# A change to a kernel

A Trainium2 kernel in raw Bass. Each change is traced through the code before it is run; then its result is given, and at the end why.

## The inputs

From the reference program:

~~~python
D_MODEL = 1024
BATCH = 1
SEQ = 1024
DEPTH = 2
DEC_BATCH = 8
DEC_SEQ = 1
PAST_LEN = 1024
PAGE_SIZE = 128
N_A = DEPTH // 2
N_B = DEPTH - N_A
M_HEADS = 4
M_DK = 128
M_DV = 256
M_CHUNK = 64
M_IN = 2 * M_HEADS * M_DK + 2 * M_HEADS * M_DV + 2 * M_HEADS
D_FF = 2816
CONV_W = 3
MLA_HEADS = 16
Q_LORA = 384
KV_LORA = 256
QK_NOPE = 64
QK_ROPE = 32
V_HEAD = 64
ROPE_THETA = 10000.0
Q_BLOCK = 128
ATT_SCALE = (QK_NOPE + QK_ROPE) ** -0.5
EPS = 1e-6
kernel_name = 'yoco_mlstm_mla_convffn_adaln_step'
~~~

## The kernel

This version passes the check below. Parts that the changes do not touch are left out, as marked.

~~~python
from contextlib import ExitStack, contextmanager
import concourse.bass as bass
from concourse import mybir
F32 = mybir.dt.float32
F32R = mybir.dt.float32r
I32 = mybir.dt.int32
ALU = mybir.AluOpType
ACT = mybir.ActivationFunctionType
AX = mybir.AxisListType
P = 128
D = 1024
KT = D // P
SEQ = 1024
NS = 8
NT = SEQ + NS
CH = NT // 3
NC9 = NS + 1
HEADS = 4
# ... lines 19 to 21 left out
EPS = 1e-6
MH = 16
KVL = 256
QL = 384
ATT_SCALE = float(64 + 32) ** -0.5
BIG = 1e30
SH1, SC1, GT1, SH2, SC2, GT2 = 0, 8, 16, 24, 32, 40
# ... lines 29 to 35 stand in the diff
FF_UNITS = 3 * NF
U_DKV = U_FF0 + FF_UNITS
U_DQ = U_DKV + 3
U_PAIR = U_DQ + 3
UPP = 6
U_FF1 = U_PAIR + 4 * UPP
NU = U_FF1 + FF_UNITS
T_N0 = 0
T_GATES = 1
T_COLS = 2
T_HEAD, TPH = 3, 22
T_N1 = T_HEAD + HEADS * TPH
T_FF0 = T_N1 + 1
TPF = 12
FF_FILLS = 4 + 10 * TPF + 8
T_N2 = T_FF0 + FF_FILLS
T_DKV = T_N2 + 1
T_CKN = T_DKV + 3
T_DQ = T_CKN + 1
T_QN = T_DQ + 3
T_PAIR, TPP, TP1 = T_QN + 1, 50, 21
T_SAMP = T_PAIR + 4 * TPP
TPS = 4
T_N3 = T_SAMP + NS * TPS
T_FF1 = T_N3 + 1
T_N4 = T_FF1 + FF_FILLS
# ... lines 62 to 65 left out
        self.eng, self.sem, self.base, self.k, self.i, self.per = eng, sem, 0, 0, None, 0
    def done(self, ins):
        ins.then_inc(self.sem, 1)
        self.k += 1
    def sync(self):
        at = self.base + self.k
        self.eng.wait_ge(self.sem, at if self.i is None else self.i * self.per + at)
    def link(self, ins):
        self.done(ins)
        self.sync()
# ... lines 76 to 78 left out
        self.k, self.per = 0, per
# ... lines 80 to 88 left out
def program(nc, t, ctx):
    def sb(name, shape, dt=F32, scope=ctx):
        return scope.enter_context(nc.sbuf_tensor(name, shape, dt))
    def sem(name):
        return ctx.enter_context(nc.semaphore(name))
    ps = ctx.enter_context(nc.psum_tensor("ps", [P, 8, 512], F32))
# ... lines 95 to 98 left out
    def flat(T, n, off=0):
        o = 1536 * (T % 2) + off
        return psf[:, o:o + n]
    START, LIMIT = 16512, 229344
    class Region:
        def __init__(self, at):
            self.at = at
        def __call__(self, name, shape, dt=F32):
            n = 4
            for d in shape[1:]:
                n *= d
            n = (n + 31) // 32 * 32
            out = nc.alloc_sbuf_tensor_at(name, shape, dt, offset=self.at)
            self.at += n
            assert self.at <= LIMIT, (name, self.at, LIMIT)
            return out
    R = Region(START)
# ... lines 116 to 119 left out
    araw = [R(f"ada_raw{j}", [P, KT, P]) for j in range(2)]
    mod = R("mod", [P, NMOD, NC9])
    b_ada = R("b_ada", [P, NMOD])
    sc = R("silu_c", [P, KT, NC9])
    amul = R("norm_mul", [P, KT, NC9])
    gn = R("norm_gain", [P, 6, KT])
    gf = R("final_gain", [P, KT])
# ... lines 127 to 133 stand in the diff
    hnh_m, hnl_m = R("hn_head_m", [P, KT, NT], F32R), R("hn_rest_m", [P, KT, NT], F32R)
    o_nbuf = R.at
# ... lines 136 to 139 left out
    R.at = o_pair
    oh, ol = R("o_head", [P, 2, NT], F32R), R("o_rest", [P, 2, NT], F32R)
    squares = Region(o_pair)("h_squares", [P, NCK, DV])
    o_hs = R.at
# ... lines 144 to 156 left out
    sd, sh, sq2 = R("s_den", [P, 2, NS]), R("s_h", [P, 2, NS]), R("s_sq", [P, 2, NS])
# ... lines 158 to 164 stand in the diff
    Q = Region(o_hs)
    t3 = Q("gate_cols", [96, SEQ])
    rows = Q("gate_rows", [HEADS, 3, NT])
# ... lines 168 to 181 left out
    B0 = dict(hnh=hnh_m, hnl=hnl_m, acc=acc_m, rstd=rstd_m,
              sq=nbuf_m[:, 0:2048].rearrange("p (j n) -> p j n", j=2),
              xr=nbuf_m[:, 0:2048].rearrange("p (j n) -> p j n", j=2),
              hf=nbuf_m[:, 2048:4096].rearrange("p (j n) -> p j n", j=2))
    R = Region(LIMIT - 2 * 4 * KT * P)
# ... lines 187 to 199 stand in the diff
        d["cw"], d["cwl"] = R(f"conv_w{n}", [P, NF, 4]), R(f"conv_w_now{n}", [P, 2, 4])
        d["cb"], d["cbl"] = R(f"conv_buf{n}", [P, NF, 2, NS]), R(f"conv_buf_now{n}", [P, 2, 2, NS])
        d["co"], d["keep"] = R(f"conv_out{n}", [P, NF, 10]), R(f"conv_keep{n}", [P, 2, 10])
        d["cv"], d["sil"] = nbuf[:, 0:NT], nbuf[:, NT:2 * NT]
# ... lines 204 to 212 stand in the diff
    L["cos"], L["sin"] = R("cos", [P, NT]), R("sin", [P, NT])
# ... lines 214 to 216 left out
    o_L = R.at
    hn_L = [R("hn_head_l", [P, KT, NT], F32R)]
    hn_L.append(R("hn_rest_l", [P, KT, NT], F32R))
# ... lines 220 to 226 stand in the diff
    L["ta0"], L["tb0"] = L["sqt"], nbuf_l[:, 0:NT]
    BL = dict(hnh=hn_L[0], hnl=hn_L[1], acc=acc_l, rstd=rstd_l,
              sq=nbuf_l[:, 0:2048].rearrange("p (j n) -> p j n", j=2),
              xr=nbuf_l[:, 0:2048].rearrange("p (j n) -> p j n", j=2),
# ... lines 231 to 237 stand in the diff
    N["amask"] = R("causal_mask", [P, P])
    N["nm"], N["rs"], N["ri"] = R("neg_max", [P, 2]), R("row_sum", [P, 4]), R("row_inv", [P, 2])
    o_att = R.at
# ... lines 241 to 247 left out
    R = Region(o_att)
# ... lines 249 to 259 left out
    Z["nm"], Z["rs"], Z["ri"] = R("z_neg_max", [MH, 1]), R("z_sum", [MH, 1]), R("z_inv", [MH, 1])
# ... lines 261 to 267 stand in the diff
    x_loaded = sem("x_loaded")
    ones_ready = sem("ones_ready")
# ... lines 270 to 278 left out
    conv_loaded = sem("conv_loaded")
# ... lines 280 to 285 stand in the diff
    full = sem("full")
# ... lines 287 to 296 stand in the diff
    hn_ready = sem("hn_ready")
# ... lines 298 to 351 left out
    a_loaded = [sem("a_loaded0"), sem("a_loaded1")]
    free = [sem("free0"), sem("free1")]
# ... lines 354 to 356 left out
    A = Steps(nc.scalar, act_step)
    def fl(eng, T, i=0, tper=0):
        eng.wait_ge(full, T + 1 + i * tper)
    def ev(eng, T, i=0, tper=0):
        eng.wait_ge(free[T % 2], T // 2 + 1 + i * (tper // 2))
    def take(T, i=0, tper=0):
        if not (isinstance(i, int) and T // 2 + i * (tper // 2) == 0):
            nc.tensor.wait_ge(free[T % 2], T // 2 + i * (tper // 2))
    def load_unit(u, i=0, per=0, n=KT):
        if not (isinstance(i, int) and u + i * per < 2):
            nc.sync.wait_ge(w_split, u - 1 + i * per)
        at = u + i * per
        nc.sync.dma_start(raw[u % 2][:, 0:n, :], t["w_units"][bass.ds(at, 1), :, 0:n, :]
                          .rearrange("a p k c -> p (a k) c")).then_inc(w_loaded[u % 2], 16)
    def split_unit(u, i, per, free_fill, tper, n=KT):
# ... lines 372 to 375 left out
        pool.tensor_tensor(hi[s][:, 0:n, :], raw[u % 2][:, 0:n, :],
                           ones[:, :].unsqueeze(1).to_broadcast([P, n, P]), ALU.mult).then_inc(w_head, 1)
        pool.wait_ge(w_head, u + 1 + i * per)
        pool.tensor_tensor(lo[s][:, 0:n, :], raw[u % 2][:, 0:n, :], hi[s][:, 0:n, :].bitcast(F32),
                           ALU.subtract).then_inc(w_split, 1)
    def ring(u):
        return (u % 2) if u < U_FF0 else (u - U_FF0) % 3
    def load_ada(u, i=0, per=0):
        if not (isinstance(i, int) and u + i * per < 2):
            nc.sync.wait_ge(a_used, u - 1 + i * per)
# ... lines 386 to 408 stand in the diff
            for c, (a, b) in enumerate(cols):
                mm = nc.tensor.matmul(out(c), w, v[:, a:b], start=(first and p_ == 0),
# ... lines 411 to 413 left out
    def pe_up(u, i, per, T, tper, xh, xl, wait_k=None):
        pe, s = nc.tensor, ring(u + per)
        pe.wait_ge(w_split, u + 1 + i * per)
        take(T, i, tper)
        for kt in range(KT):
            if wait_k is not None:
                pe.wait_ge(hn_ready, wait_k + kt)
# ... lines 421 to 431 left out
    def dve_add_down(T, i, tper, gate, tmp):
        dve = nc.vector
        for m in range(KT):
# ... lines 435 to 441 left out
            dve.scalar_tensor_tensor(x[:, m, 2 * CH:SEQ], v[:, 2, 0:SEQ - 2 * CH], g,
                                     x[:, m, 2 * CH:SEQ], ALU.mult, ALU.add).then_inc(x_done, 1)
            dve.tensor_tensor(tmp[:, m, :], v[:, 2, SEQ - 2 * CH:CH], mod[:, gate + m, 1:NC9],
                              ALU.mult).then_inc(free[(T + m) % 2], 1)
        ev(dve, T + KT - 1, i, tper)
        dve.tensor_tensor(x[:, :, SEQ:NT], x[:, :, SEQ:NT], tmp[:, :, :], ALU.add)\
           .then_inc(x_done, 1)
    def act_squares(n, x_final, B):
# ... lines 450 to 456 stand in the diff
        x_final(KT)
        act.activation(nsm[:, :, :], x[:, :, SEQ:NT], ACT.Square).then_inc(sq_ready, 1)
    def x_in(k):
# ... lines 460 to 528 stand in the diff
                                  hnh[:, k - 1, 0:SEQ].bitcast(F32), ALU.subtract)\
                   .then_inc(hn_ready, 1)
    def act_norm_out(n, shift_tile, B, used=None):
# ... lines 532 to 534 left out
        for k in range(KT):
            act.wait_ge(xr_ready, 8 * n + k + 1)
            if k >= 2:
                act.wait_ge(hn_ready, 9 * n + k)
            act.activation(B["hf"][:, k % 2, :], B["xr"][:, k % 2, :], ACT.Identity,
                           bias=mod[:, shift_tile + k, 0:1], scale=amul[:, k, 0:1])\
               .then_inc(xr_used, 1)
            act.wait_ge(xr_used, 8 * n + k + 1)
            act.activation(B["hnh"][:, k, 0:SEQ], B["hf"][:, k % 2, :], ACT.Copy).then_inc(hf_ready, 1)
    def ff_units():
# ... lines 545 to 566 stand in the diff
            split_unit(U + k, 0, 0, last if k < 3 else T, 0)
        with nc.gpsimd.Fori(1, 11) as i:
            for k in range(6):
# ... lines 570 to 576 stand in the diff
            for g in range(2):
# ... lines 578 to 584 stand in the diff
            pe_down([U2, U2 + 1], i, per, T2, tper, [(hh[:, f, :], hl[:, f, :]) for f in range(2)])
        with pe.Fori(1, 11) as i:
# ... lines 587 to 594 stand in the diff
    def conv_tile(S_dve, F, f, i, T, tper, hbase):
# ... lines 596 to 604 left out
        S_dve.done(dve.tensor_copy(F["keep"][:, f, 0:2], a[:, SEQ:SEQ + 2]))
        S_dve.link(dve.tensor_copy(F["keep"][:, f, 2:10], a[:, 2 + SEQ:]))
# ... lines 607 to 612 left out
        dve.scalar_tensor_tensor(cv[:, SEQ:NT], F["cbl"][:, f, 0, :], w(0), cv[:, SEQ:NT],
                                 ALU.mult, ALU.add).then_inc(cv_ready, 1)
        fl(dve, T + 1, i, tper)
        dve.wait_ge(sil_ready, hbase + 2 * i + f + 1)
        dve.tensor_tensor(ht[:, f, :].rearrange("p (c n) -> p c n", n=CH),
                          si[:, :].rearrange("p (c n) -> p c n", n=CH), slot(T + 1),
                          ALU.mult).then_inc(free[(T + 1) % 2], 1)
    def rest_of_h(F, f, i, hbase):
        nc.vector.wait_ge(hh_ready, hbase + 2 * i + f + 1)
        nc.vector.tensor_tensor(F["hl"][:, f, :], F["htmp"][:, f, :], F["hh"][:, f, :].bitcast(F32),
                                ALU.subtract).then_inc(h_ready, 1)
    def dve_ffn(S, n, layer, T, F, gate, ada):
        dve = nc.vector
# ... lines 626 to 647 stand in the diff
    def act_ffn(n, layer, T, F):
# ... lines 649 to 671 left out
    def sp_mlstm(M):
# ... lines 673 to 697 left out
        def units(h, ks):
            for k in ks:
# ... lines 700 to 711 stand in the diff
        rest_of_head(0)
        with sp.Fori(1, HEADS) as h:
# ... lines 714 to 719 left out
        sp.wait_ge(head_free, HEADS)
        head_outs(HEADS - 1)
        sp.wait_ge(head_out, 64 * HEADS)
# ... lines 723 to 787 left out
    def pe_mlstm(M):
        pe = nc.tensor
        hnh, hnl = M["hnh"], M["hnl"]
# ... lines 791 to 795 left out
        mm.then_inc(full, 1)
        qT, kT, vT, va, p_, wk, qw, ca, hs = (M[n] for n in ("qT", "kT", "vT", "va", "p", "wk", "qw", "caug", "hs"))
        ck = lambda a, c: a[:, c * P:(c + 1) * P]
        with pe.Fori(0, HEADS) as h:
# ... lines 800 to 805 stand in the diff
                for c in range(NCK):
                    mm = pe.transpose(flat(T(k), P, c * P), ck(src, c), ident[:, :])
                mm.then_inc(full, 1)
# ... lines 809 to 812 left out
            mm.then_inc(full, 1)
            take(T(8), h, TPH)
# ... lines 815 to 820 stand in the diff
                    bb = 4 * g + b
                    mm = pe.matmul(flat(T(8), DV, b * DV), ident[0:NS, bb:bb + 1].to_broadcast([NS, P]),
# ... lines 823 to 836 left out
            mm.then_inc(full, 1)
# ... lines 838 to 845 stand in the diff
                pe.matmul(H, ck(p_, c), va[:, c, :], start=True, stop=False)
                pe.wait_ge(c_upd, 1 + c + 8 * h)
                pe.matmul(flat(T(9), DV + 1, 1024), wk[:, c, :], va[:, c, :], start=True, stop=True)\
# ... lines 849 to 857 stand in the diff
# ... lines 858 to 860 left out
                mm.then_inc(full, 1)
# ... lines 862 to 864 left out
    def act_mlstm(M):
        act = nc.scalar
        act_rows(M)
        with A.loop(0, HEADS, M["act_per"]) as h:
# ... lines 869 to 880 left out
            for c in range(NCK):
                ins = act.activation(M["wk"][:, c, :], flat(T(4), P, c * P), ACT.Copy,
                                     scale=M["colh"][:, 1, c:c + 1])
# ... lines 884 to 917 left out
    def dve_mlstm(S, M):
# ... lines 919 to 921 left out
        with S.loop(0, HEADS, M["dve_per"]) as h:
# ... lines 923 to 944 left out
            for j in range(2):
                fl(dve, T(5 + j), h, TPH)
                dve.tensor_copy(M["va"][:, :, j * P:(j + 1) * P],
                                flat(T(5 + j), SEQ).rearrange("p (c n) -> p c n", n=P))\
                   .then_inc(free[T(5 + j) % 2], 1)
            fl(dve, T(7), h, TPH)
            dve.wait_ge(decay_ready, 1 + h)
            dve.tensor_tensor(M["p"][:, :], flat(T(7), SEQ), M["dm"][:, :, :].rearrange("p c n -> p (c n)"),
# ... lines 953 to 958 stand in the diff
# ... lines 959 to 978 left out
            fl(dve, T(8), h, TPH)
            dve.tensor_scalar(M["sv"][:, 0, :], flat(T(8), NS, 1024 + 64), 1.0 / DV, EPS, ALU.mult, ALU.add)\
# ... lines 981 to 987 stand in the diff
# ... lines 988 to 992 left out
# ... lines 993 to 999 stand in the diff
            S.link(dve.reciprocal(hd[:, 1, :], hd[:, 0, :]))
# ... lines 1001 to 1008 left out
            dve.tensor_tensor(hs[:, :, 0:DV], hs[:, :, 0:DV],
                              hd[:, 0, :].unsqueeze(2).to_broadcast([P, NCK, DV]), ALU.mult)\
# ... lines 1011 to 1016 stand in the diff
# ... lines 1017 to 1019 left out
                dve.scalar_tensor_tensor(of[:, j, 0:SEQ], flat(T(12 + j), SEQ), M["ghl"][:, j:j + 1],
                                         M["so"][:, j, 0:SEQ], ALU.mult, ALU.mult)\
                   .then_inc(free[T(12 + j) % 2], 1)
# ... lines 1023 to 1025 left out
            for j in range(2):
                dve.wait_ge(oh_ready, j + 1 + 2 * h)
# ... lines 1028 to 1033 stand in the diff
    NG = len(GROUPS)
    def pool_mla():
# ... lines 1036 to 1040 left out
        used = [2, 3, 23, 24, 49, 49]
# ... lines 1042 to 1045 left out
    def sp_mla():
# ... lines 1047 to 1050 left out
        with nc.sync.Fori(0, 4) as i:
            for k in range(UPP):
                load_unit(U_PAIR + k, i, UPP, 2 if k in (1, 3) else KT)
# ... lines 1054 to 1069 stand in the diff
        if tiles == 3:
# ... lines 1071 to 1078 stand in the diff
        for k in range(tiles):
            dve.wait_ge(lat_head, first + k + 1)
# ... lines 1081 to 1093 stand in the diff
    def dve_latent(S, B, L):
        dve = nc.vector
        T = T_DKV + 2
# ... lines 1097 to 1100 left out
        dve.tensor_tensor(c3(tb[64:96, :]), slot(T)[96:128], c3(sin[96:128, :]), ALU.mult)\
           .then_inc(free[T % 2], 1)
        ev(dve, T)
# ... lines 1104 to 1115 stand in the diff
        ckh, ckl, cqh, cql = L["ckh"], L["ckl"], L["cqh"], L["cql"]
# ... lines 1117 to 1421 left out
    def dve_samples(S, Z, L, N):
# ... lines 1423 to 1460 left out
            S.done(dve.tensor_copy(Z["at"][r, :, :], v[r, :, e, :]))
        S.sync()
        dve.sem_inc(z_dve, 1)
        dve.wait_ge(a_used, NMOD + KT)
        S.link(dve.tensor_tensor(nsm[:, :, :], ps[:, 6, 0:KT * NS].rearrange("p (k b) -> p k b", b=NS),
                                 mod[:, MODL + GT1:MODL + GT1 + KT, 1:NC9], ALU.mult))
        dve.tensor_tensor(x[:, :, SEQ:NT], x[:, :, SEQ:NT], nsm[:, :, :], ALU.add).then_inc(x_done, 1)
    block = ctx.enter_context(nc.Block())
    @block.sync
    def _(sp):
        for dst, name in ((sc, "c"), (b_ada, "b_ada"), (gn, "gains"), (ident, "ident"), (cmask, "cmask"),
                          (reset, "reset"), (gf, "g_final"), (gh, "g_head"), (bg, "b_gates"), (m0, "state_m")):
# ... lines 1473 to 1482 stand in the diff
                sp_mla()
# ... lines 1484 to 1490 stand in the diff
            if l == 0:
# ... lines 1492 to 1498 left out
        sp.wait_ge(out_done, 16 * 8)
# ... lines 1500 to 1529 stand in the diff
        act.dma_start(N["amask"][:, :], t["amask"]).then_inc(tables_in, 16)
        act.wait_ge(out_done, 16 * 6)
# ... lines 1532 to 1577 stand in the diff
        dve.wait_ge(tables_in, 48)
# ... lines 1579 to 1591 stand in the diff
# ... lines 1592 to 1594 left out
def kernel(**a):
# ... lines 1596 to 1601 left out
    tr = _np.transpose
    def up(w):
        return tr(w.reshape(8, 128, -1, 128), (2, 1, 0, 3))
# ... lines 1605 to 1612 left out
    units = [up(wg)]
# ... lines 1614 to 1632 left out
    w_o = down(a["w_o"][0])
    for i in range(4):
        for pp in range(2):
# ... lines 1636 to 1643 left out
            uv[0, :, 0:2] = tr(wuv[:, :, hs].reshape(2, 128, 128), (1, 0, 2))
# ... lines 1645 to 1651 stand in the diff
    row = _np.arange(128)
# ... lines 1653 to 1705 left out
~~~

## The check

Each version is built for the chip and then run in the instruction-level simulator with its race detector on. The run must end, and the outputs must be finite and agree with the reference within bounds. A version can fail by a data race, a semaphore race, a deadlock, NaN or inf, wrong values, a read of memory that it has not written, or a refusal by the build. The simulator fills memory that was never written with NaN and refuses most reads of bytes that still belong to an earlier tile. The race detector takes semaphore waits and drains, with what follows from them, as order. Queue order serves between TensorE's matmuls and transposes, except in the row-tile case below; on another engine it does not order a compute instruction's write after an earlier compute instruction's read, whatever the distance. It also counts as data races, when nothing orders them, two engines on one PSUM bank and 32-partition quadrant, reads included; two matmuls from different row tiles of one tiling mode into one bank and quadrant; and two Pool instructions in which different Q7 cores both read or both write the same 16 partitions, the cores being counted from each operand's start partition. A wait on an engine's compute instruction covers its earlier compute instructions. Most reads of SBUF or PSUM bytes last written under another tensor's name are refused, padding included.

## Change 1, to the kernel above

~~~diff
--- before.py
+++ after.py
@@ -29,7 +29,8 @@
 MODL = 48
 SHKV, SCKV = 96, 104
 NMOD = 112
-ADA_HEAD, ADA_FF = 6, 6
+G_HEAD, GPH = 4, 3
+G_FF = G_HEAD + GPH * HEADS
 U_GATES = 0
 U_HEAD, UPH = 1, 8
 U_FF0 = U_HEAD + HEADS * UPH
@@ -127,7 +128,7 @@
     ident = R("ident", [P, P])
     ones = R("ones", [P, P])
     nsm = R("norm_samples", [P, KT, NS])
-    var, dev, inv = R("var", [P, 9]), R("dev", [P, 9]), R("inv", [P, 9])
+    eps = R("eps", [P, 1])
     tmp = R("x_samples_add", [P, KT, NS])
     BASE = R.at
     R = Region(BASE)
@@ -158,7 +159,8 @@
     sv, hv, hd = R("s_var", [P, 2, NS]), R("h_var", [P, 3, NCK]), R("h_den", [P, 2, NCK])
     gh, ghl = R("g_head", [P, HEADS, 2]), R("g_head_now", [P, 2])
     bg, m0, mp = R("b_gates", [HEADS, 2]), R("m_old", [HEADS, NS]), R("m_prev", [HEADS, NCK])
-    acc_m = Region(o_hs)("norm_acc_m", [P, 1152])
+    ada_rows = [R("ada_rows_m", [NC9, 2, 512])]
+    acc_m = Region(o_hs)("norm_acc_m", [P, NT])
     rstd_m = Region(o_bc)("rstd_m", [P, NT])
     Q = Region(o_pair)
     g_, li, lf, m_ = (Q(n, [HEADS, NT]) for n in ("gate_g", "gate_li", "gate_lf", "gate_m"))
@@ -187,13 +189,14 @@
     hi.append(R("w_hi2", [P, KT, P], F32R))
     lo.append(R("w_lo2", [P, KT, P], F32R))
     TOP = LIMIT - 2 * 4 * KT * P
+    ada_rows.append(Region(TOP - 4096)("ada_rows_f", [NC9, 2, 512]))
     def ffn_buffers(n):
         R = Region(BASE)
         d = {}
         d["hnh"], d["hnl"] = R(f"hn_head_f{n}", [P, KT, NT], F32R), R(f"hn_rest_f{n}", [P, KT, NT], F32R)
         nbuf = R(f"norm_buf_f{n}", [P, 4096])
         d["hh"], d["hl"] = R(f"h_head{n}", [P, 2, NT], F32R), R(f"h_rest{n}", [P, 2, NT], F32R)
-        d["acc"] = R(f"norm_acc_f{n}", [P, 1152])
+        d["acc"] = R(f"norm_acc_f{n}", [P, NT])
         d["aext"] = R(f"a_ext{n}", [P, 2, 2 + NT])
         d["rstd"] = R(f"rstd_f{n}", [P, NT])
         d["htmp"] = R(f"h_tmp{n}", [P, 2, NT])
@@ -204,9 +207,11 @@
         d["sq"] = d["xr"] = nbuf[:, 0:2048].rearrange("p (j n) -> p j n", j=2)
         d["hf"] = nbuf[:, 2048:4096].rearrange("p (j n) -> p j n", j=2)
         d["tmp"] = tmp
-        assert R.at <= TOP
+        assert R.at <= TOP - 4096
         return d
     F0, F1 = ffn_buffers(0), ffn_buffers(1)
+    R = Region(BASE)
+    B1 = dict(F0, sq=R("norm_squares_f0", [P, 2, SEQ]), acc=R("norm_sum_f0", [P, NT]))
     R = Region(BASE)
     L = {}
     L["ckh"], L["ckl"] = R("ck_head", [P, 2, NT], F32R), R("ck_rest", [P, 2, NT], F32R)
@@ -220,7 +225,7 @@
     nbuf_l = R("norm_buf_l", [P, 4 * NT])
     L["ckr"] = R("ck_raw", [P, 2, NT])
     L["sqt"] = nbuf_l[:, 3 * NT:4 * NT]
-    acc_l = R("norm_acc_l", [P, 1152])
+    acc_l = R("norm_acc_l", [P, NT])
     rstd_l = R("rstd_l", [P, NT])
     assert R.at <= TOP, (R.at, TOP)
     L["cqr"] = nbuf_l[:, 0:3 * NT].rearrange("p (j n) -> p j n", j=3)
@@ -231,7 +236,7 @@
               hf=nbuf_l[:, 2048:4096].rearrange("p (j n) -> p j n", j=2))
     R = Region(o_L)
     sq_l = R("norm_squares_l", [P, 2, SEQ])
-    B2 = dict(BL, sq=sq_l, acc=R("norm_sum_l", [P, 1152]))
+    B2 = dict(BL, sq=sq_l, acc=R("norm_sum_l", [P, NT]))
     R = Region(o_L)
     L["cqh"], L["cql"] = R("cq_head", [P, 3, NT], F32R), R("cq_rest", [P, 3, NT], F32R)
     N = dict(qsn=qsn, qsp=qsp, act_per=PER["act_n"], dve_per=PER["dve_n"])
@@ -261,7 +266,7 @@
     Z["ol"], Z["olT"] = R("o_latent", [MH, KVL]), R("o_latent_turned", [P, 2, MH, NS])
     Z["at"] = R("att_samples", [P, KT, NS])
     Z["dve_per"] = PER["dve_z"]
-    B3 = dict(F1, sq=R("norm_squares_f1", [P, 2, SEQ]))
+    B3 = dict(F1, sq=R("norm_squares_f1", [P, 2, SEQ]), acc=Region(BASE)("norm_sum_f1", [P, NT]))
     assert R.at <= TOP, (R.at, TOP)
     yb = Region(BASE)("y_tiles", [P, KT, NT])
     s_const = sem("s_const")
@@ -280,6 +285,8 @@
     w_split = sem("w_split")
     w_head = sem("w_head")
     a_used = sem("a_used")
+    a_rows = sem("a_rows")
+    a_turned = sem("a_turned")
     a_free = sem("a_free")
     act_step = sem("act_step")
     dve_step = sem("dve_step")
@@ -287,10 +294,6 @@
     sq_ready = sem("sq_ready")
     sq_used = sem("sq_used")
     ss_ready = sem("ss_ready")
-    ss_full = sem("ss_full")
-    var_ready = sem("var_ready")
-    dev_ready = sem("dev_ready")
-    inv_ready = sem("inv_ready")
     xr_ready = sem("xr_ready")
     xr_used = sem("xr_used")
     hf_ready = sem("hf_ready")
@@ -386,23 +389,34 @@
         at = u + i * per
         nc.sync.dma_start(araw[u % 2][:, :, :], t["ada_units"][bass.ds(at, 1)]
                           .rearrange("a p k c -> p (a k) c")).then_inc(a_loaded[u % 2], 16)
-    def pe_ada(u, n, i=0, per=0, batch=0, bper=0):
+    def pe_ada_units(g, parts, bank, i=0, per=0, before=None):
         pe = nc.tensor
-        if not (isinstance(i, int) and batch + i * bper == 0):
-            pe.wait_ge(a_free, batch + i * bper)
-        for k in range(n):
-            pe.wait_ge(a_loaded[(u + k) % 2], ((u + k) // 2 + 1) * 16 + i * (per // 2 * 16))
-            for kt in range(KT):
-                mm = pe.matmul(ps[:, 6, k * NC9:(k + 1) * NC9], araw[(u + k) % 2][:, kt, :],
-                               sc[:, kt, :], start=(kt == 0), stop=(kt == KT - 1))
+        if 0 in parts and before is not None:
+            pe.wait_ge(a_free, before + i * per)
+        for a in parts:
+            pe.wait_ge(a_loaded[a % 2], (2 * g + a // 2 + 1) * 16 + i * (per * 32))
+            for k in range(2):
+                mm = pe.matmul(ps[0:NC9, bank, :], sc[:, 2 * a + k, :],
+                               araw[a % 2][:, 4 * k:4 * k + 4, :].rearrange("p q c -> p (q c)"),
+                               start=(a + k == 0), stop=(a + k == 4 and a == 3))
             mm.then_inc(a_used, 1)
-    def dve_ada(u, n, i=0, per=0):
+    def dve_ada_rows(g, bank, i=0, per=0):
+        nc.vector.wait_ge(a_used, 4 * g + 4 + i * (per * 4))
+        nc.vector.tensor_copy(ada_rows[g >= G_FF - 1][:, bank - 6, :], ps[0:NC9, bank, :]).then_inc(a_rows, 1)
+    def pe_ada_turn(g, bank, i=0, per=0):
+        pe = nc.tensor
+        pe.wait_ge(a_rows, g + 1 + i * per)
+        for k in range(4):
+            mm = pe.matmul(ps[:, bank, k * NC9:(k + 1) * NC9], ada_rows[g >= G_FF - 1][:, bank - 6, k * P:(k + 1) * P],
+                           ident[0:NC9, 0:NC9], start=True, stop=True)
+        mm.then_inc(a_turned, 1)
+    def dve_ada(g, bank, i=0, per=0):
         dve = nc.vector
-        dve.wait_ge(a_used, u + n + i * per)
-        at = u + i * per
-        dve.tensor_tensor(mod[:, bass.ds(at, n), :],
-                          ps[:, 6, 0:n * NC9].rearrange("p (n c) -> p n c", c=NC9),
-                          b_ada[:, bass.ds(at, n)].unsqueeze(2).to_broadcast([P, n, NC9]),
+        dve.wait_ge(a_turned, g + 1 + i * per)
+        at = 4 * g + i * (4 * per)
+        dve.tensor_tensor(mod[:, bass.ds(at, 4), :],
+                          ps[:, bank, 0:4 * NC9].rearrange("p (n c) -> p n c", c=NC9),
+                          b_ada[:, bass.ds(at, 4)].unsqueeze(2).to_broadcast([P, 4, NC9]),
                           ALU.add).then_inc(a_free, 1)
     def products(out, wh, wl, xh, xl, cols, first, last):
         for p_, (w, v) in enumerate(((wh, xh), (wh, xl), (wl, xh))):
@@ -450,7 +464,7 @@
         act = nc.scalar
         for k in range(KT):
             x_final(k)
-            used = 7 * n + (0 if k < 2 else max(1, k - 2))
+            used = 6 * n + (0 if k < 2 else max(1, k - 2))
             if used:
                 act.wait_ge(sq_used, used)
             act.activation(B["sq"][:, k % 2, :], x[:, k, 0:SEQ], ACT.Square).then_inc(sq_ready, 1)
@@ -460,69 +474,62 @@
         nc.scalar.wait_ge(x_loaded, 16 * KT)
     def x_added(xd):
         return lambda k: nc.scalar.wait_ge(x_done, xd + k + 1)
-    def dve_sum_squares(n, B):
-        dve = nc.vector
-        acc, sq = B["acc"], B["sq"]
-        dve.memset(acc[:, NT:], 0.0)
-        for k in range(1, KT):
-            dve.wait_ge(sq_ready, 9 * n + k + 1)
+    def pool_sum_squares(n, B):
+        pool, acc, sq = nc.gpsimd, B["acc"], B["sq"]
+        for k in range(1, KT - 1):
+            pool.wait_ge(sq_ready, 9 * n + k + 1)
             if k > 1:
-                dve.wait_ge(sq_used, 7 * n + k - 1)
-            dve.tensor_tensor(acc[:, 0:SEQ], sq[:, 0, :] if k == 1 else acc[:, 0:SEQ], sq[:, k % 2, :],
-                              ALU.add).then_inc(sq_used, 1)
-        dve.wait_ge(sq_ready, 9 * n + 9)
-        dve.tensor_reduce(acc[:, SEQ:NT], nsm[:, :, :].rearrange("p k s -> p s k"), AX.X, ALU.add)\
-           .then_inc(ss_ready, 1)
-    def pe_inverse(r, T, B):
+                pool.wait_ge(sq_used, 6 * n + k - 1)
+            pool.tensor_tensor(acc[:, 0:SEQ], sq[:, 0, :] if k == 1 else acc[:, 0:SEQ], sq[:, k % 2, :],
+                               ALU.add).then_inc(sq_used, 1)
+    def dve_sum_samples(n, B):
+        nc.vector.wait_ge(sq_ready, 9 * n + 9)
+        nc.vector.tensor_reduce(B["acc"][:, SEQ:NT], nsm[:, :, :].rearrange("p k s -> p s k"),
+                                AX.X, ALU.add).then_inc(ss_ready, 1)
+    SUMS = [(0, 512), (512, SEQ), (SEQ, NT)]
+    def pe_total(n, r, T, B):
         pe = nc.tensor
+        pe.wait_ge(sq_used, 6 * n + 6)
+        take(T)
+        for a, b in SUMS[:2]:
+            pe.matmul(flat(T, b - a, a), ones[:, :], B["acc"][:, a:b], start=True, stop=False)
+        pe.wait_ge(sq_ready, 9 * n + 8)
+        for a, b in SUMS[:2]:
+            pe.matmul(flat(T, b - a, a), ones[:, :], B["sq"][:, 1, a:b], start=False, stop=True)
         pe.wait_ge(ss_ready, r + 1)
-        for j in range(9):
-            mm = pe.matmul(ps[:, 7, j:j + 1], B["acc"][:, j * P:(j + 1) * P], ones[:, 0:1],
-                           start=True, stop=True)
-        mm.then_inc(ss_full, 1)
-        pe.wait_ge(inv_ready, r + 1)
-        take(T)
-        for j in range(9):
-            w = P if j < 8 else NS
-            mm = pe.matmul(flat(T, w, j * P), inv[:, j:j + 1].to_broadcast([P, P]), ident[:, 0:w],
-                           start=True, stop=True)
-        mm.then_inc(full, 1)
-    def dve_inverse(r, width):
-        dve = nc.vector
-        dve.wait_ge(ss_full, r + 1)
-        dve.tensor_scalar(var[:, :], ps[:, 7, 0:9], 1.0 / width, EPS, ALU.mult, ALU.add)\
-           .then_inc(var_ready, 1)
-        dve.wait_ge(dev_ready, r + 1)
-        dve.reciprocal(inv[:, :], dev[:, :]).then_inc(inv_ready, 1)
-    def act_inverse(r, T, dst):
+        pe.matmul(flat(T, NS, SEQ), ones[:, :], B["acc"][:, SEQ:NT], start=True, stop=True)\
+          .then_inc(full, 1)
+    def act_std(T, width, dst):
         act = nc.scalar
-        act.wait_ge(var_ready, r + 1)
-        act.activation(dev[:, :], var[:, :], ACT.Sqrt).then_inc(dev_ready, 1)
         fl(act, T)
-        act.activation(dst, flat(T, NT), ACT.Copy).then_inc(free[T % 2], 1)
-    def dve_norm_out(n, T, gain, scale_tile, shift_tile, B, S, used=None):
+        act.activation(dst, flat(T, NT), ACT.Sqrt, scale=1.0 / width, bias=eps[:, 0:1])\
+           .then_inc(free[T % 2], 1)
+    def dve_norm_out(n, T, gain, scale_tile, shift_tile, B, S, used=None, keep=False):
         dve = nc.vector
         hnh, hnl, xr, hf, rstd = B["hnh"], B["hnl"], B["xr"], B["hf"], B["rstd"]
         S.done(dve.scalar_tensor_tensor(amul[:, :, :], mod[:, scale_tile:scale_tile + KT, :], 1.0,
                                         gn[:, gain, :].unsqueeze(2).to_broadcast([P, KT, NC9]),
                                         ALU.add, ALU.mult))
-        ev(dve, T)
-        S.link(dve.tensor_tensor(nsm[:, :, :], x[:, :, SEQ:NT],
-                                 rstd[:, SEQ:NT].unsqueeze(1).to_broadcast([P, KT, NS]), ALU.mult))
-        S.link(dve.tensor_tensor(nsm[:, :, :], nsm[:, :, :], amul[:, :, 1:NC9], ALU.mult))
-        S.link(dve.tensor_tensor(nsm[:, :, :], nsm[:, :, :], mod[:, shift_tile:shift_tile + KT, 1:NC9],
-                                 ALU.add))
-        if used is not None:
-            fl(dve, used)
-        S.link(dve.tensor_copy(hnh[:, :, SEQ:NT], nsm[:, :, :]))
-        dve.tensor_tensor(hnl[:, :, SEQ:NT], nsm[:, :, :], hnh[:, :, SEQ:NT].bitcast(F32),
-                          ALU.subtract).then_inc(hn_ready, 1)
+        if not keep:
+            ev(dve, T)
+            S.link(dve.reciprocal(rstd[:, :], rstd[:, :]))
         for k in range(KT + 1):
             if k < KT:
                 if k >= 2 or n:
                     dve.wait_ge(xr_used, 8 * n + max(0, k - 1))
                 dve.tensor_tensor(xr[:, k % 2, :], x[:, k, 0:SEQ], rstd[:, 0:SEQ], ALU.mult)\
                    .then_inc(xr_ready, 1)
+            if k == 1:
+                S.link(dve.tensor_tensor(nsm[:, :, :], x[:, :, SEQ:NT],
+                                         rstd[:, SEQ:NT].unsqueeze(1).to_broadcast([P, KT, NS]), ALU.mult))
+                S.link(dve.tensor_tensor(nsm[:, :, :], nsm[:, :, :], amul[:, :, 1:NC9], ALU.mult))
+                S.link(dve.tensor_tensor(nsm[:, :, :], nsm[:, :, :],
+                                         mod[:, shift_tile:shift_tile + KT, 1:NC9], ALU.add))
+                if used is not None:
+                    fl(dve, used)
+                S.link(dve.tensor_copy(hnh[:, :, SEQ:NT], nsm[:, :, :]))
+                dve.tensor_tensor(hnl[:, :, SEQ:NT], nsm[:, :, :], hnh[:, :, SEQ:NT].bitcast(F32),
+                                  ALU.subtract).then_inc(hn_ready, 1)
             if k:
                 dve.wait_ge(hf_ready, 8 * n + k)
                 dve.tensor_tensor(hnl[:, k - 1, 0:SEQ], hf[:, (k - 1) % 2, :],
@@ -545,22 +552,26 @@
         fills = [0, 1, 2, 3] + [4, 5, 13, 13, 14, 15]
         return fills
     def sp_ffn(U, ada, l, F):
-        def loads(u, a, i, units, adas):
-            for k in units:
-                load_unit(u + k, i, 6)
+        def adas(u, i=0):
             if ada is not None:
-                for k in adas:
-                    load_ada(a + k, i, 6)
-        A = ada if ada is not None else 0
-        loads(U, A, 0, range(2), range(2))
+                for k in range(4):
+                    load_ada(u + k, i, 4)
+        for k in range(2):
+            load_unit(U + k)
         nc.sync.wait_ge(ss_ready, (2, 6)[l])
         nc.sync.dma_start(F["cw"][:, :, :], t["conv_w"][l]).then_inc(conv_loaded, 16)
         nc.sync.dma_start(F["cb"][:, :, :, :], t["state_conv"][l]).then_inc(conv_loaded, 16)
-        loads(U, A, 0, range(2, 4), range(2, 4))
+        for k in range(2, 4):
+            load_unit(U + k)
+        if ada is not None:
+            for g in range(2):
+                adas(4 * (ada + g))
         with nc.sync.Fori(1, 11) as i:
-            loads(U + 4 - 6, A + 4 - 6, i, range(2), range(2))
-            loads(U + 4 - 6, A + 4 - 6, i, range(2, 6), range(2, 6))
-        loads(U + 64, 0, 0, range(2), ())
+            for k in range(6):
+                load_unit(U + 4 - 6 + k, i, 6)
+            adas(4 * (ada + 2 - 1) if ada is not None else 0, i)
+        for k in range(2):
+            load_unit(U + 64 + k)
     def pool_ffn(U, T, last):
         fills = ff_units()
         for k in range(4):
@@ -570,7 +581,7 @@
                 split_unit(U + 4 + k - 6, i, 6, T + fills[4 + k - 3] - 12, 12)
         for k in range(2):
             split_unit(U + 64 + k, 0, 0, T + 9 * 12 + fills[4 + k + 3], 0)
-    def pe_ffn(n, U, T, F, ada, batch):
+    def pe_ffn(n, U, T, F, ada):
         pe = nc.tensor
         hnh, hnl, hh, hl = F["hnh"], F["hnl"], F["hh"], F["hl"]
         for f in range(2):
@@ -578,7 +589,10 @@
                 pe_up(U + 2 * f + g, 0, 0, T + 2 * f + g, 0, hnh, hnl,
                       9 * n + 2 if f + g == 0 else None)
         if ada is not None:
-            pe_ada(ada, 4, 0, 0, batch)
+            for g in range(2):
+                pe_ada_units(ada + g, range(4), 6 + g, before=ada if g == 0 else None)
+            for g in range(2):
+                pe_ada_turn(ada + g, 6 + g)
         base = 22 * (1 if n > 2 else 0)
         def down(i, per, tper, U2, T2):
             pe.wait_ge(h_ready, base + 2 * i)
@@ -587,8 +601,10 @@
             for g in range(2):
                 pe_up(U + 4 + g - 6, i, 6, T + 4 + g - 12, 12, hnh, hnl)
             if ada is not None:
-                pe_ada(ada + 4 - 6, 6, i, 6, batch, 1)
+                pe_ada_units(ada + 2 - 1, range(4), 6, i, 1, ada + 2 - 1)
             down(i, 6, 12, U + 6 - 6, T + 6 - 12)
+            if ada is not None:
+                pe_ada_turn(ada + 2 - 1, 6, i, 1)
             for g in range(2):
                 pe_up(U + 8 + g - 6, i, 6, T + 14 + g - 12, 12, hnh, hnl)
         down(11, 0, 0, U + 64, T + 4 + 120)
@@ -626,22 +642,30 @@
         hbase = 22 * layer
         dve.wait_ge(conv_loaded, 32 * (layer + 1))
         dve.memset(F["aext"][:, :, 0:2], 0.0).then_inc(aext_zero, 1)
-        def round_(i, per, tper, T2, A2, an, first):
+        def round_(i, tper, T2, first):
             S.done(dve.tensor_copy(F["cwl"][:, :, :], F["cw"][:, bass.ds(2 * i, 2), :]))
             S.link(dve.tensor_copy(F["cbl"][:, :, :, :], F["cb"][:, bass.ds(2 * i, 2), :, :]))
             conv_tile(S, F, 0, i, T2, tper, hbase)
-            if ada is not None:
-                dve_ada(A2, an, i, per)
+            if ada is not None and first:
+                for g in range(2):
+                    dve_ada_rows(ada + g, 6 + g)
+            elif ada is not None:
+                dve_ada_rows(ada + 2 - 1, 6, i, 1)
             if not first:
                 dve_add_down(T2 + 2, i, tper, gate, F["tmp"])
+            if ada is not None and first:
+                for g in range(2):
+                    dve_ada(ada + g, 6 + g)
+            elif ada is not None:
+                dve_ada(ada + 2 - 1, 6, i, 1)
             rest_of_h(F, 0, i, hbase)
             conv_tile(S, F, 1, i, T2 + (2 if first else 10), tper, hbase)
             S.done(dve.tensor_copy(F["co"][:, bass.ds(2 * i, 2), :], F["keep"][:, :, :]))
             rest_of_h(F, 1, i, hbase)
-        round_(0, 0, 0, T, ada, 4, True)
+        round_(0, 0, T, True)
         per = 2 + 14 + 1
         with S.loop(1, 11, per) as i:
-            round_(i, 6, 12, T + 4 - 12, None if ada is None else ada + 4 - 6, 6, False)
+            round_(i, 12, T + 4 - 12, False)
         dve_add_down(T + 124, 0, 0, gate, F["tmp"])
         S.sync()
         dve.sem_inc(co_ready, 1)
@@ -700,12 +724,12 @@
                 load_unit(U_HEAD + k, h, UPH)
         def ada(h, ks):
             for k in ks:
-                load_ada(24 + k, h, ADA_HEAD)
+                load_ada(4 * G_HEAD + k, h, 4 * GPH)
         def rest_of_head(h):
             units(h, range(2, 4))
             ada(h, range(2))
             units(h, range(4, 6))
-            ada(h, range(2, ADA_HEAD))
+            ada(h, range(2, 4 * GPH))
             units(h, range(6, 8))
         head_loads(0)
         units(0, range(2))
@@ -800,6 +824,7 @@
             T = lambda k: T_HEAD + k
             for k in range(4):
                 pe_up(U_HEAD + k, h, UPH, T(k), TPH, hnh, hnl)
+            pe_ada_units(G_HEAD, range(2), 6, h, GPH, G_HEAD)
             for k, src in ((4, kT[:, :]), (5, vT[:, 0, :]), (6, vT[:, 1, :])):
                 ev(pe, T(k - 3), h, TPH)
                 take(T(k), h, TPH)
@@ -815,6 +840,7 @@
             for j in range(2):
                 mm = pe.transpose(flat(T(8), P, 1024 + j * P)[0:NS], vT[:, j, SEQ:NT], ident[:, :])
             mm.then_inc(samp_pe, 1)
+            pe_ada_units(G_HEAD, range(2, 4), 6, h, GPH)
             for g in range(2):
                 pe.wait_ge(samp_dve, 1 + g + 5 * h)
                 for b in range(4):
@@ -838,8 +864,13 @@
             for k in (4, 5, 6, 7):
                 ev(pe, T(k), h, TPH)
             pe.wait_ge(qw_ready, 1 + h)
+            pe_ada_turn(G_HEAD, 6, h, GPH)
             take(T(9), h, TPH)
             for c in range(NCK):
+                if c == 4:
+                    pe_ada_turn(G_HEAD + 1, 7, h, GPH)
+                pe_ada_units(G_HEAD + 1 + c // 4, [c % 4], 7 - c // 4, h, GPH,
+                             G_HEAD + c // 4)
                 if c >= 2:
                     pe.wait_ge(h_free, c - 1 + 8 * h)
                 H = flat(T(9), DV + 1, 512 * (c % 2))
@@ -849,9 +880,10 @@
                   .then_inc(c_full, 1)
                 mm = pe.matmul(H, ck(qw, c), ca[:, :], start=False, stop=True)
                 mm.then_inc(full if c == NCK - 1 else h_full, 1)
-            pe_ada(24, ADA_HEAD, h, ADA_HEAD, 3, 1)
             for k in (4, 5):
                 pe_up(U_HEAD + k, h, UPH, T(k + 6), TPH, hnh, hnl)
+                if k == 4:
+                    pe_ada_turn(G_HEAD + 2, 6, h, GPH)
             for j in range(2):
                 take(T(12 + j), h, TPH)
                 if j == 0:
@@ -953,6 +985,7 @@
                               ALU.mult).then_inc(free[T(7) % 2], 1)
             dve.wait_ge(samp_pe, 1 + 4 * h)
             dve.tensor_copy(M["vs"][:, :], flat(T(8), DV, 1024)[0:NS]).then_inc(samp_dve, 1)
+            dve_ada_rows(G_HEAD, 6, h, GPH)
             dve.wait_ge(cs_scaled, 1 + h)
             for g in range(2):
                 dve.wait_ge(samp_pe, 2 + g + 4 * h)
@@ -981,7 +1014,12 @@
                .then_inc(samp_var, 1)
             dve.wait_ge(samp_dev, 1 + h)
             dve.reciprocal(sd[:, 1, :], M["sv"][:, 1, :]).then_inc(free[T(8) % 2], 1)
+            dve_ada(G_HEAD, 6, h, GPH)
             for c in range(NCK):
+                if c == 4:
+                    dve_ada_rows(G_HEAD + 1, 7, h, GPH)
+                if c == 5:
+                    dve_ada(G_HEAD + 1, 7, h, GPH)
                 dve.wait_ge(c_full, c + 1 + 8 * h)
                 dve.wait_ge(c_upd, c + 1 + 8 * h)
                 if c < NCK - 1:
@@ -993,7 +1031,7 @@
                 dve.scalar_tensor_tensor(caug[:, :], caug[:, :], w, flat(T(9), DV + 1, 1024),
                                          ALU.mult, ALU.add)\
                    .then_inc(c_upd if c < NCK - 1 else free[T(9) % 2], 1)
-            dve_ada(24, ADA_HEAD, h, ADA_HEAD)
+            dve_ada_rows(G_HEAD + 2, 6, h, GPH)
             hs, hd, hv = M["hs"], M["hd"], M["hv"]
             S.link(dve.scalar_tensor_tensor(hd[:, 0, :], hs[:, :, DV], -1.0, hs[:, :, DV], ALU.mult, ALU.max))
             S.link(dve.tensor_tensor(hd[:, 0, :], hd[:, 0, :], colh[:, 2, :], ALU.max))
@@ -1011,6 +1049,7 @@
                .then_inc(hs_ready, 1)
             S.link(dve.tensor_tensor(sh[:, :, :], sh[:, :, :], sd[:, 1:2, :].to_broadcast([P, 2, NS]), ALU.mult))
             S.link(dve.tensor_copy(M["ghl"][:, :], M["gh"][:, bass.ds(h, 1), :]))
+            dve_ada(G_HEAD + 2, 6, h, GPH)
             ev(dve, T(11), h, TPH)
             for j in range(2):
                 of = M["of"]
@@ -1028,6 +1067,7 @@
                 dve.tensor_tensor(M["ol"][:, j, :], M["of"][:, j, :], M["oh"][:, j, :].bitcast(F32),
                                   ALU.subtract).then_inc(hho_ready, 1)
             dve.sem_inc(head_free, 1)
+            dve.wait_ge(a_free, G_HEAD + GPH + h * GPH)
             dve_add_down(T(14), h, TPH, GT1, M["tmp"])
     HALVES = [(0, 512), (512, 1024)]
     GROUPS = [(n, k0, min(4, n % 8 + 1 - k0)) for n in range(16) for k0 in range(0, n % 8 + 1, 4)]
@@ -1054,16 +1094,22 @@
     def pe_latent(B, L):
         for k in range(3):
             pe_up(U_DKV + k, 0, 0, T_DKV + k, 0, B["hnh"], B["hnl"], 9 * 2 + 2 if k == 0 else None)
-        pe_inverse(3, T_CKN, B)
+        pe_latent_total(3, T_CKN, B)
         for k in range(3):
             pe_up(U_DQ + k, 0, 0, T_DQ + k, 0, B["hnh"], B["hnl"], 9 * 3 + 2 if k == 0 else None)
-        pe_inverse(4, T_QN, B)
-    def dve_latent_norm(S, r, T, raw_, tiles, gcol, width, B, xh, xl, first):
+        pe_latent_total(4, T_QN, B)
+    def pe_latent_total(r, T, B):
+        pe = nc.tensor
+        pe.wait_ge(ss_ready, r + 1)
+        take(T)
+        for a, b in SUMS:
+            mm = pe.matmul(flat(T, b - a, a), ones[:, :], B["acc"][:, a:b], start=True, stop=True)
+        mm.then_inc(full, 1)
+    def dve_latent_norm(S, T, raw_, tiles, gcol, B, xh, xl, first):
         dve = nc.vector
         for k in range(tiles):
             ev(dve, T + k)
         acc, two = B["acc"][:, 0:NT], L["sqt"][:, :]
-        S.done(dve.memset(B["acc"][:, NT:], 0.0))
         S.done(dve.tensor_tensor(two, raw_[:, 1, :], raw_[:, 1, :], ALU.mult))
         S.link(dve.tensor_tensor(acc, raw_[:, 0, :], raw_[:, 0, :], ALU.mult))
         S.link(dve.tensor_tensor(acc, acc, two, ALU.add))
@@ -1071,8 +1117,8 @@
             S.link(dve.tensor_tensor(two, raw_[:, 2, :], raw_[:, 2, :], ALU.mult))
             S.link(dve.tensor_tensor(acc, acc, two, ALU.add))
         dve.sem_inc(ss_ready, 1)
-        dve_inverse(r, width)
         ev(dve, T + 3 if tiles == 3 else T_CKN)
+        S.link(dve.reciprocal(acc, acc))
         for k in range(tiles):
             dve.scalar_tensor_tensor(raw_[:, k, :], raw_[:, k, :], gcol(k), acc, ALU.mult, ALU.mult)\
                .then_inc(lat_ready, 1)
@@ -1081,13 +1127,13 @@
             S.done(dve.tensor_tensor(xl[:, k, :], raw_[:, k, :], xh[:, k, :].bitcast(F32), ALU.subtract))
         S.sync()
         dve.sem_inc(lat_split, 1)
-    def act_latent_norm(r, T, raw_, tiles, B, xh, first):
+    def act_latent_norm(T, raw_, tiles, B, xh, first):
         act = nc.scalar
         for k in range(tiles):
             fl(act, T + k)
             act.activation(raw_[:, k, :].rearrange("p (c n) -> p c n", n=CH), slot(T + k), ACT.Copy)\
                .then_inc(free[(T + k) % 2], 1)
-        act_inverse(r, T_QN if tiles == 3 else T_CKN, B["acc"][:, 0:NT])
+        act_std(T_QN if tiles == 3 else T_CKN, KVL if tiles == 2 else QL, B["acc"][:, 0:NT])
         for k in range(tiles):
             act.wait_ge(lat_ready, first + k + 1)
             act.activation(xh[:, k, :], raw_[:, k, :], ACT.Copy).then_inc(lat_head, 1)
@@ -1104,12 +1150,12 @@
         S.sync()
         S.link(dve.tensor_tensor(L["kpr"][64:96, :], ta[64:96, :], tb[64:96, :], ALU.add))
         S.done(dve.tensor_copy(L["kps"][:, :], L["kpr"][64:96, SEQ:NT]))
-        dve_latent_norm(S, 3, T_DKV, L["ckr"], 2, lambda k: gn[:, 5, k:k + 1], KVL, B,
+        dve_latent_norm(S, T_DKV, L["ckr"], 2, lambda k: gn[:, 5, k:k + 1], B,
                         L["ckh"], L["ckl"], 0)
         S.link(dve.tensor_copy(L["cks"][:, :, :], L["ckr"][:, :, SEQ:NT]))
         dve.sem_inc(latent_out, 1)
-        dve_norm_out(3, T_N2, 2, MODL + SC1, MODL + SH1, B, S, T_DKV + 2)
-        dve_latent_norm(S, 4, T_DQ, L["cqr"], 3, lambda k: gn[:, 5, 2 + k:3 + k], QL, B,
+        dve_norm_out(3, T_N2, 2, MODL + SC1, MODL + SH1, B, S, T_DKV + 2, keep=True)
+        dve_latent_norm(S, T_DQ, L["cqr"], 3, lambda k: gn[:, 5, 2 + k:3 + k], B,
                         L["cqh"], L["cql"], 2)
     def pe_attention(L, N):
         pe = nc.tensor
@@ -1473,10 +1519,9 @@
             sp.dma_start(dst[tuple(slice(None) for _ in dst.shape)], t[name]).then_inc(s_const, 16)
         for k in range(KT):
             sp.dma_start(x[:, k, :], t["x"][:, k, :]).then_inc(x_loaded, 16)
-        for u in range(24):
+        load_unit(0)
+        for u in range(4 * G_HEAD):
             load_ada(u)
-            if u == 8:
-                load_unit(0)
         sp_mlstm(M)
         for l, (n, F, U) in enumerate(((1, F0, U_FF0), (4, F1, U_FF1))):
             if l == 1:
@@ -1484,7 +1529,7 @@
                 sp_samples(Z)
                 for m in range(KT):
                     load_ada(NMOD + m)
-            sp_ffn(U, MODL if l == 0 else None, l, F)
+            sp_ffn(U, G_FF if l == 0 else None, l, F)
             sp.wait_ge(co_ready, l + 1)
             sp.dma_start(t["conv_out"][l], F["co"][:, :, :]).then_inc(out_done, 16)
             sp.dma_start(t["conv_prev"][l], F["cb"][:, :, 1, :]).then_inc(out_done, 16)
@@ -1500,30 +1545,36 @@
         sp.wait_ge(head_out, 64 * HEADS)
     @block.gpsimd
     def _(pool):
-        pool.wait_ge(ones_ready, 1)
+        pool.wait_ge(ones_ready, 2)
+        pool_sum_squares(0, B0)
         pool_mlstm()
+        pool_sum_squares(1, B1)
         pool_ffn(U_FF0, T_FF0, T_N1 - 1)
+        pool_sum_squares(2, B2)
         pool_mla()
+        pool_sum_squares(3, B3)
         pool_ffn(U_FF1, T_FF1, T_PAIR + 4 * TPP - 1)
+        pool_sum_squares(4, F1)
     @block.scalar
     def _(act):
         act.wait_ge(s_const, 10 * 16)
+        act.wait_ge(ones_ready, 2)
         act.activation(sc[:, :, :], sc[:, :, :], ACT.Silu).then_inc(silu_ready, 1)
         act_squares(0, x_in, B0)
-        act_inverse(0, T_N0, B0["rstd"][:, :])
+        act_std(T_N0, D, B0["rstd"][:, :])
         act_norm_out(0, SH1, B0)
         act_mlstm(M)
-        act_squares(1, x_added(27), F0)
-        act_inverse(1, T_N1, F0["rstd"][:, :])
+        act_squares(1, x_added(27), B1)
+        act_std(T_N1, D, F0["rstd"][:, :])
         act_norm_out(1, SH2, F0)
         act_ffn(1, 0, T_FF0, F0)
         act_squares(2, x_added(126), B2)
         act.wait_ge(out_done, 16 * 4)
-        act_inverse(2, T_N2, BL["rstd"][:, :])
+        act_std(T_N2, D, BL["rstd"][:, :])
         act_norm_out(2, SHKV, BL)
-        act_latent_norm(3, T_DKV, L["ckr"], 2, BL, L["ckh"], 0)
+        act_latent_norm(T_DKV, L["ckr"], 2, BL, L["ckh"], 0)
         act_norm_out(3, MODL + SH1, BL, T_DKV + 2)
-        act_latent_norm(4, T_DQ, L["cqr"], 3, BL, L["cqh"], 2)
+        act_latent_norm(T_DQ, L["cqr"], 3, BL, L["cqh"], 2)
         act.wait_ge(latent_out, 1)
         act.dma_start(t["ckv_out"], L["ckr"][:, :, :]).then_inc(out_done, 16)
         act.dma_start(t["kpe_out"], L["kpr"][64:96, :]).then_inc(out_done, 16)
@@ -1532,46 +1583,52 @@
         act_attention(N)
         act_samples(Z)
         act_squares(3, lambda k: ev(act, T_PAIR + 42 + k + 3 * TPP) if k < KT else act.wait_ge(x_done, 136), B3)
-        act_inverse(5, T_N3, F1["rstd"][:, :])
+        act_std(T_N3, D, F1["rstd"][:, :])
         act_norm_out(4, MODL + SH2, F1)
         act_ffn(4, 1, T_FF1, F1)
         act_squares(4, x_added(226), F1)
-        act_inverse(6, T_N4, F1["rstd"][:, :])
+        act_std(T_N4, D, F1["rstd"][:, :])
     @block.tensor
     def _(pe):
         pe.wait_ge(s_const, 10 * 16)
-        pe.wait_ge(ones_ready, 1)
+        pe.wait_ge(ones_ready, 2)
         pe.wait_ge(silu_ready, 1)
-        for b in range(3):
-            pe_ada(8 * b, 8, batch=b)
-        pe_inverse(0, T_N0, B0)
+        for g in range(G_HEAD):
+            pe_ada_units(g, range(4), 6 + g % 2, before=g - 1 if g > 1 else None)
+            if g:
+                pe_ada_turn(g - 1, 6 + (g - 1) % 2)
+        pe_ada_turn(G_HEAD - 1, 6 + (G_HEAD - 1) % 2)
+        pe_total(0, 0, T_N0, B0)
         pe_mlstm(M)
-        pe_inverse(1, T_N1, F0)
-        pe_ffn(1, U_FF0, T_FF0, F0, MODL, 7)
-        pe_inverse(2, T_N2, B2)
+        pe_total(1, 1, T_N1, B1)
+        pe_ffn(1, U_FF0, T_FF0, F0, G_FF)
+        pe_total(2, 2, T_N2, B2)
         pe_latent(BL, L)
         pe_attention(L, N)
         pe_samples(Z, L, N)
-        pe_inverse(5, T_N3, F1)
-        pe_ffn(4, U_FF1, T_FF1, F1, None, 0)
-        pe_inverse(6, T_N4, F1)
+        pe_total(3, 5, T_N3, B3)
+        pe_ffn(4, U_FF1, T_FF1, F1, None)
+        pe_total(4, 6, T_N4, F1)
     @block.vector
     def _(dve):
         S = Steps(dve, dve_step)
+        dve.memset(eps[:, :], EPS).then_inc(ones_ready, 1)
         dve.memset(ones[:, :], 1.0).then_inc(ones_ready, 1)
         dve.wait_ge(s_const, 10 * 16)
-        for b in range(3):
-            dve_ada(8 * b, 8)
-        dve_sum_squares(0, B0)
-        dve_inverse(0, D)
+        for g in range(G_HEAD):
+            dve_ada_rows(g, 6 + g % 2)
+            if g:
+                dve_ada(g - 1, 6 + (g - 1) % 2)
+        dve_ada(G_HEAD - 1, 6 + (G_HEAD - 1) % 2)
+        dve.wait_ge(a_free, G_HEAD)
+        dve_sum_samples(0, B0)
         dve_norm_out(0, T_N0, 0, SC1, SH1, B0, S)
         dve_mlstm(S, M)
-        dve_sum_squares(1, F0)
-        dve_inverse(1, D)
+        dve_sum_samples(1, B1)
         dve_norm_out(1, T_N1, 1, SC2, SH2, F0, S)
-        dve_ffn(S, 1, 0, T_FF0, F0, GT2, MODL)
-        dve_sum_squares(2, B2)
-        dve_inverse(2, D)
+        dve_ffn(S, 1, 0, T_FF0, F0, GT2, G_FF)
+        dve.wait_ge(a_free, NMOD // 4)
+        dve_sum_samples(2, B2)
         dve_norm_out(2, T_N2, 4, SCKV, SHKV, BL, S)
         dve.wait_ge(tables_in, 32)
         dve_latent(S, BL, L)
@@ -1579,13 +1636,12 @@
         dve.wait_ge(out_done, 16 * 6)
         dve_attention(S, L, N)
         dve_samples(S, Z, L, N)
-        dve_sum_squares(3, B3)
-        dve_inverse(5, D)
+        dve_sum_samples(3, B3)
         dve_norm_out(4, T_N3, 3, MODL + SC2, MODL + SH2, F1, S)
         dve_ffn(S, 4, 1, T_FF1, F1, MODL + GT2, None)
-        dve_sum_squares(4, F1)
-        dve_inverse(6, D)
+        dve_sum_samples(4, F1)
         ev(dve, T_N4)
+        S.link(dve.reciprocal(F1["rstd"][:, :], F1["rstd"][:, :]))
         for k in range(KT):
             dve.scalar_tensor_tensor(yb[:, k, :], x[:, k, :], gf[:, k:k + 1],
                                      F1["rstd"][:, :], ALU.mult, ALU.mult).then_inc(y_ready, 1)
@@ -1645,7 +1701,9 @@
             units.append(uv)
         units.append(w_o[2 * i:2 * i + 2])
     units += ffn(1)
-    ada = [up(a["w_ada"][0]), up(a["w_ada"][1]), up(a["w_ada_kv"]), up(a["w_o"][0])]
+    def groups(w):
+        return tr(w.reshape(4, 2, 128, -1, 512), (3, 0, 2, 1, 4)).reshape(-1, 128, 8, 128)
+    ada = [groups(a["w_ada"][0]), groups(a["w_ada"][1]), groups(a["w_ada_kv"]), up(a["w_o"][0])]
     pos = _np.arange(1032).astype(f32)
     pos[1024:] = 1024
     freq = (f32(10000.0) ** (-_np.arange(16, dtype=f32) / f32(16))).astype(f32)
~~~

### Trace

1. Hunks in order.
- Constants: ADA_* become G_HEAD=4, GPH=3, G_FF=16.
- `var/dev/inv` go and `eps` comes; `ada_rows_m` (4096 bytes) and `ada_rows_f` at TOP-4096 come; the `acc` tiles shrink to NT.
- B1 gets squares and sum at BASE; B3's sum moves to BASE.
- Semaphores: `a_rows` and `a_turned` added, four inverse ones removed.
- The adaLN product becomes 512-wide rows in banks 6/7, copied to SBUF and turned by matmul.
- Squares are summed on Pool and totalled by a ones matmul. ACT takes Sqrt with bias `eps`; DVE takes the reciprocal.
- The sample part of the norm moves to k==1.
- SP, PE and DVE schedules for ada in prelude, heads and FFN; host packing `groups`.

2. Group counts. Prelude gives 4 groups, heads 3*4=12, FFN 2+10=12: 28 = NMOD/4. Units: 16+48+48=112, so `dve.wait_ge(a_used, NMOD + KT)` in the samples still holds at 120.

3. Host layout. `reshape(4, 2, 128, -1, 512)` splits row as (a,k,p), so kt=2a+k. A unit is [p, 4k+q, c]. PE uses `sc[:, 2*a+k, :]` against `araw[...][:, 4k:4k+4, :]`, the same kt. Output is [9,512] fp32, exactly one bank. Start holds only at a=0,k=0; stop only at a=3,k=1. The turn has K=9, rhs `ident[0:9,0:9]`, output [128,9] at columns 9k. The layouts agree.

4. Prelude: can banks 6/7 collide? PE: units0(b6), units1(b7), turn0(b6, a_rows>=1), units2(b6, a_free>=1), turn1(b7, a_rows>=2), units3(b7, a_free>=2). DVE: rows0, rows1, ada0, rows2, ada1, rows3, ada2, ada3. Each PE write into a bank waits for that bank's last DVE read. SBUF slot 0 is rewritten by rows2 after a_used>=12, which follows turn0 on PE. Closed.

5. Heads, h=0. Unit 16+a has parity a%2; the wait (8+a//2+1)*16 matches, and each head adds 6*16=96=3*32. rows4 waits a_used>=20; PE issues parts 2,3 before waiting on `samp_dve`, while DVE has already incremented it once before rows4. turn4 waits a_rows>=5. At c=0, a_free>=4 guards bank 7. At c=4 PE waits a_rows>=6; DVE reaches its c==4 once `c_full` 4 and `c_upd` are met, and a_used>=24 is met by the part issued at c=3. Group 6 starts in bank 6 after a_free>=5, which is ada4. turn6 follows pe_up 4 and waits a_rows>=7, made after DVE's c loop. At h=3 the `a_rows` and `a_free` waits add 9, the `a_used` waits 36. No cycle.

6. SP in the head: ada 2..11 now precedes units 6,7. Ada 11 waits for ada 9, used at c=5. PE needs units 6,7 only after that, and units 4,5 are loaded before. Closed. GT1 is tiles 16..23, groups 4 and 5; the added `a_free` wait for 7+3h covers them before `dve_add_down`.

7. FFN loop: could six weight loads ahead of the ada loads starve PE? Load U+9 needs U+7 split; its fill is T+4, made by pe_up U+4, before `pe_ada_units`. So SP reaches the ada loads. At i=1: a_free>=18, a_used>=76, a_rows>=19, and mod index 72 = 4*18. At i=10 the group is 27, index 108. Rows are copied before `dve_add_down`, and the turn comes after `down`, so neither side holds the other.

8. Squares. Pool makes six increments a norm. ACT at k=2,3 waits 6n+1, at k=4 6n+2, at k=7 6n+5: the Pool step reading that slot is done each time. Pool waits on its own `sq_used` before rereading `acc`. PE waits 6n+6, then sq_ready 9n+8 for tile 7 in slot 1. Samples are covered by ss_ready. Output flat 0..1032 is three aligned pieces, all written.

9. Norm output order. Samples increment `hn_ready` at k==1 before tile 0, so both ACT's 9n+k and PE's 9n+2+kt keep their meaning. With keep=True, `amul` is synced by the first link at k==1; ACT reads it after `xr_ready`, a later DVE instruction. `rstd_l` already holds the reciprocal from norm 2.

10. Overlays. B1's squares lie on `hnh_m`. ACT starts after x_done 28, which follows PE's last pe_up of head 3. F0's `hnh` is written only after PE's total, through `full` and `free`. B2's sum lies on old F0 operands, behind x_done. SP's conv loads wait ss_ready 2, now the sample sum. That needs sq_ready 18, so ACT passed `sq_used` 11 and Pool has left `pool_mlstm`. B3's sum lies on `ckh`; the attention reads end before ACT's wait on the last pair fills. Whether `pe_samples` reads `ckh` is in left-out lines.

11. Space. Taking the four left-out lines as x, raw, hi, lo, BASE is 89152. FFN: +66048+16384+16512+4128+8272+4128+8256, then 352+32+1408+128+896+96, gives 215792 against 217056. It fits by 1264 bytes. The M region's total cannot be formed. If `ada_rows_m` reaches `w_hi2`, unit U_FF0+2 is split only after fill T_N1-1, later than the last turn. `ada_rows_f` is first written in FF0, after the heads.

12. Start-up and operands. `ones_ready` counts two DVE memsets, and Pool, ACT and PE all wait 2. ACT's bias is a [128,1] SBUF operand; Pool touches only SBUF. The Trainium skill's PSUM page says `first_mm` clears bits over bank and quadrant; no second accumulation group is open in bank 6 or 7, so the row sums split across c keep their bits.

13. Latents: the sum is linked before ss_ready; ACT overwrites `acc` after `full`, and DVE inverts it after `ev` with a link. Final norm likewise. mod reads for later norms follow a_free 28.

14. Weighing: no printed line gives a fault. The riskiest new access is Pool's write of B3's sum at BASE while samples finish, closed for attention by ACT's fill waits; the unseen M size is the other residue. The forecast is a pass.

Verdict before the run: it passes the check (chance of passing: 80 in 100).

### Result

The version failed with a data race.

~~~text
RaceCondition: Single-core race (core 0)
WRITE(conv_w1_141) without proper synchronization with prior op READ(norm_squares_f1_206) which is Pool instruction #287, but this WRITE is only synchronized with Pool instructions through #286. The current op is SDMA packets on HWDGE queue of SP (qSPDynamicHW) engines 0,1,2,3,4,5,6,7,8,9,10,11,12,13,14,15 (#450 on engine 0).
Prior Instruction I-1965 :  PL TensorTensor wait:S[sq_used]>=23 out=[dt.float32@norm_sum_f1_207_set:[[1032, 128], [1, 1024]]] in=[dt.float32@norm_sum_f1_207_set:[[1032, 128], [1, 1024]], dt.float32@norm_squares_f1_206_set:[[2048, 128], [1, 1024]]] op=AluOpType.add  update:S[sq_used]++1
Current Instruction I-1498 :  SP DMACopy wait:S[ss_ready]>=6 out=[dt.float32@conv_w1_141_set:[[88, 128], [1, 88]]] in=[dt.float32@in_conv_w_set+11264:[[88, 128], [1, 88]]] queue=qSPDynamicHW mode=Copy oob_is_err=True cce_op=AluOpType.bypass single_packet=False ant_dge_precooked=True  update:S[conv_loaded]+=16
~~~

## Why change 1 failed

Another version passed the same check. Against the failing version:

~~~diff
--- before.py
+++ after.py
@@ -558,7 +558,7 @@
                     load_ada(u + k, i, 4)
         for k in range(2):
             load_unit(U + k)
-        nc.sync.wait_ge(ss_ready, (2, 6)[l])
+        fl(nc.sync, (T_N1, T_N3)[l])
         nc.sync.dma_start(F["cw"][:, :, :], t["conv_w"][l]).then_inc(conv_loaded, 16)
         nc.sync.dma_start(F["cb"][:, :, :, :], t["state_conv"][l]).then_inc(conv_loaded, 16)
         for k in range(2, 4):
~~~

SP gates the `conv_w` load with `nc.sync.wait_ge(ss_ready, (2, 6)[l])`. After the change the sixth `ss_ready` comes from `dve_sum_samples(3, B3)`, which waits only for `sq_ready` 36, ACT's last square. ACT writes tile 7 once `sq_used` is 18+5=23. Pool's k=6 add also waits for 23 and raises the count to 24: this is I-1965, reading slot 0 of `norm_squares_f1`. So ss_ready=6 proves Pool only through k=5 ("#286"), while I-1498 writes `conv_w1` over those bytes.

Before, DVE did every add ahead of its `tensor_reduce`, so its `ss_ready` covered them all.

The deciding rule comes from the check: a wait covers only what its increment follows. The repair, `fl(nc.sync, (T_N1, T_N3)[l])`, waits for the last matmul of `pe_total`. PE waits there for `sq_used` 6n+6=24, and its own reads of `sq` and `acc` end with that matmul. This cures the order, and also covers PE's reads, which the old wait left open as well.

A chip is exposed: nothing delays the DMA until Pool finishes, so convolution weights could enter the sum of squares. How often the overlap bites was not run.

The trace in hindsight. Step 10 went wrong. It quoted the conv loads' wait only for 2, and asked whether Pool had left `pool_mlstm`, citing `sq_used` 11. It never took the value 6, nor asked whether the sum's last Pool and PE readers precede the load. Its own step 8 held the numbers: ACT needs 6n+5, Pool ends at 6n+6. Set beside `nc.vector.wait_ge(sq_ready, 9 * n + 9)`, they show one Pool add outside `ss_ready`. B3's separate `norm_squares_f1`, allocated in the samples' region while F1's buffers start at BASE, gave reason to suspect overlap; its exact address is not printed, and the message shows only that `conv_w1` overlaps it. Step 10 examined only B3's sum at BASE.

Step 11 has a slip: `a_ext` is 8272 bytes, rounded to 8288 by `Region`, so the total is 215808 and the margin 1248. The fit stands. Step 14's "no printed line gives a fault" is false.

To carry over. When a reduction moves to another engine but an old semaphore keeps its name and count, recheck every waiter, DMA issuers included, for what that count still proves, especially the last read of a buffer that is about to be overlaid.
